# A change to a kernel

A Trainium2 kernel in raw Bass. Each change is traced through the code before it is run; then its result is given, and at the end why.

## The inputs

From the reference program:

~~~python
D_MODEL = 1024
BATCH = 1
SEQ = 1024
DEPTH = 2
N_A_LAYERS = DEPTH // 2
N_B_LAYERS = DEPTH - N_A_LAYERS
RET_HEADS = 4
RET_QK_DIM = D_MODEL // RET_HEADS
RET_V_DIM = 2 * D_MODEL // RET_HEADS
RET_CHUNK = 128
ROPE_BASE = 10000.0
SWA_HEADS = 16
SWA_KV_HEADS = 4
SWA_GROUP = SWA_HEADS // SWA_KV_HEADS
SWA_HEAD_DIM = 64
WINDOW = 128
BLOCK = WINDOW
REL_BUCKETS = 32
REL_MAX_DIST = 128
D_FF = 2816
CONV_WIDTH = 3
NORM_EPS = 1e-6
kernel_name = "yoco_retention_swa_sink_hybrid"
_drawn_inputs = setup_inputs
def setup_inputs(seed: int = 0) -> dict:
    key = jax.random.key(seed)
    ks = jax.random.split(key, 24)
    D, F = D_MODEL, D_FF
    nrm = lambda k, shape, s: jax.random.normal(k, shape, jnp.float32) * s
    ret_in_cols = 2 * RET_HEADS * RET_QK_DIM + 2 * RET_HEADS * RET_V_DIM
    return {
        "x": nrm(ks[0], (BATCH, SEQ, D), 1.0),
        "c": nrm(ks[1], (BATCH, D), 1.0),
        "norm_g": 1.0 + nrm(ks[2], (DEPTH, 4, D), 0.05),
        "ada_w": nrm(ks[3], (DEPTH, D, 6 * D), 0.1 * D ** -0.5),
        "ada_b": nrm(ks[4], (DEPTH, 6 * D), 0.01),
        "ret_w_in": nrm(ks[5], (N_A_LAYERS, D, ret_in_cols), D ** -0.5),
        "ret_w_out": nrm(ks[6], (N_A_LAYERS, RET_HEADS * RET_V_DIM, D), (RET_HEADS * RET_V_DIM) ** -0.5),
        "kv_norm_g": 1.0 + nrm(ks[7], (D,), 0.05),
        "kv_ada_w": nrm(ks[8], (D, 2 * D), 0.1 * D ** -0.5),
        "kv_ada_b": nrm(ks[9], (2 * D,), 0.01),
        "kv_w": nrm(ks[10], (D, 2 * SWA_KV_HEADS * SWA_HEAD_DIM), D ** -0.5),
        "swa_w_q": nrm(ks[11], (N_B_LAYERS, D, SWA_HEADS * SWA_HEAD_DIM), D ** -0.5),
        "swa_w_o": nrm(ks[12], (N_B_LAYERS, SWA_HEADS * SWA_HEAD_DIM, D), (SWA_HEADS * SWA_HEAD_DIM) ** -0.5),
        "swa_sinks": nrm(ks[13], (N_B_LAYERS, SWA_HEADS), 0.5),
        "rel_bias": nrm(ks[14], (REL_BUCKETS, SWA_HEADS), 0.5),
        "ffn_w_up": nrm(ks[15], (DEPTH, D, 2 * F), D ** -0.5),
        "ffn_conv_w": nrm(ks[16], (DEPTH, CONV_WIDTH, 2 * F), CONV_WIDTH ** -0.5),
        "ffn_conv_b": nrm(ks[17], (DEPTH, 2 * F), 0.01),
        "ffn_w_down": nrm(ks[18], (DEPTH, F, D), F ** -0.5),
    }
def setup_inputs(seed=0):
    import zlib
    import numpy as np
    out = dict(_drawn_inputs(seed))
    spreads = {}
    factors = {'swa_sinks': 8.0, 'ffn_conv_b': 4.106}
    for name, (base, spread) in spreads.items():
        noise = np.random.default_rng([zlib.crc32(name.encode()), seed]).standard_normal(out[name].shape)
        drawn = base * np.exp(spread * noise) if base else spread * noise
        out[name] = __import__('jax').numpy.asarray(drawn.astype(out[name].dtype))
    for name, factor in factors.items():
        out[name] = (out[name] * factor).astype(out[name].dtype)
    return out
~~~

## The kernel

This version passes the check below. Parts that the changes do not touch are left out, as marked.

~~~python
import math
from contextlib import ExitStack
import numpy as np
import concourse.bass as bass
from concourse import mybir
F32 = mybir.dt.float32
F32R = mybir.dt.float32r
ACT = mybir.ActivationFunctionType
ALU = mybir.AluOpType
AX = mybir.AxisListType
P = 128
D = 1024
S = 1024
KT = D // P
TT = S // P
HALF = 512
RH = 4
DK = D // RH
DV = 2 * D // RH
CH = 128
NC = S // CH
# ... lines 22 to 27 left out
FT = FF // P
# ... lines 29 to 31 left out
NVEC = 14
M_SH_M0, M_SC_M0, M_GT_M0, M_SH_F0, M_SC_F0, M_GT_F0, M_SH_KV, M_SC_KV = range(8)
M_SH_M1, M_SC_M1, M_GT_M1, M_SH_F1, M_SC_F1, M_GT_F1 = range(8, 14)
RET_SLOTS = 16
RET_UPS = 12
RET_ENTRIES = RET_SLOTS + 3 * KT
FFN_SLOTS = 6 * NG
KV_SLOTS = 4
SWA_SLOTS = 4
N_FFN0 = RET_SLOTS * RH
N_KV = N_FFN0 + FFN_SLOTS
N_SWA = N_KV + KV_SLOTS
N_FFN1 = N_SWA + SWA_SLOTS * KVH
N_SLOTS = N_FFN1 + FFN_SLOTS
U_FFN0 = RET_UPS * RH
U_KV = U_FFN0 + 4 * NG
U_SWA = U_KV + KV_SLOTS
U_FFN1 = U_SWA + 2 * KVH
ADA_UNITS = {0: 4, 1: 4, 3: 4, 4: 4, 6: 8}
RET_LOCAL = [j + sum(n for a, n in ADA_UNITS.items() if a < j) for j in range(RET_SLOTS)]
RET_FIRST = 3
D_FFN0 = 4 * RH
D_SWA = D_FFN0 + 2 * NG
D_FFN1 = D_SWA + 2 * KVH
# ... lines 56 to 63 stand in the diff
C_CB = C_CW + 2 * 3 * 2 * FT
N_COLS = C_CB + 2 * 2 * FT
T_XI = 0
T_GINV = T_XI + RH * CH
T_ZETA = T_GINV + RH
T_GC = T_ZETA + RH
T_TRI = T_GC + RH
T_ID = T_TRI + CH
T_ONES = T_ID + P
# ... lines 73 to 79 stand in the diff
    ctx = ExitStack()
    with ctx:
        offset = [nc.sbuf_base + (-nc.sbuf_base) % 32]
        def put(name, cols, dt=F32, at=None):
            where = offset[0] if at is None else at
            t = nc.alloc_sbuf_tensor_at(name, [P, cols], dt, offset=where)
            if at is None:
                offset[0] += 4 * cols + (-4 * cols) % 32
            return t, where
# ... lines 89 to 91 left out
        first = put("first", N_FIRST * 1024, at=h_at)[0].ap().rearrange("p (e c) -> p e c", e=N_FIRST)
        y_acc = put("y_acc", TT * D)[0].ap().rearrange("p (t d) -> p t d", t=TT)
# ... lines 94 to 96 left out
        qk = put("qk", 4 * S, at=g_at)[0].ap().rearrange("p (f s) -> p f s", f=4)
        turned = put("turned", 2 * 1024, at=g_at + 4 * 2 * S)[0].ap().rearrange("p (r c) -> p r c", r=2)
        raw = put("raw", 2 * 1024)[0].ap().rearrange("p (r c) -> p r c", r=2)
        W_hi = put("W_hi", 2 * 1024, F32R)[0].ap().rearrange("p (r c) -> p r c", r=2)
        W_lo = put("W_lo", 2 * 1024, F32R)[0].ap().rearrange("p (r c) -> p r c", r=2)
        scr = put("scratch", 4 * 1024)[0].ap().rearrange("p (f s) -> p f s", f=4)
        state = put("state", 2 * 1024)[0].ap().rearrange("p (r c) -> p r c", r=2)
# ... lines 104 to 109 stand in the diff
        ms = put("ms", 2 * TT)[0].ap()
        rs = put("rs", 2 * TT)[0].ap()
        small = put("small", 64)[0].ap()
# ... lines 113 to 119 stand in the diff
        on = put("on", 2 * DV)[0].ap().rearrange("p (r c) -> p r c", r=2)
        assert offset[0] <= nc.sbuf_usable_end, offset[0]
        offset[0] = shared_at
        qT = put("qT", 2 * S)[0].ap().rearrange("p (f s) -> p f s", f=2)
        kd = state[:, 0, :]
        vtok = put("vtok", NB * KVH * HD)[0].ap().rearrange("p (b c) -> p b c", b=NB)
# ... lines 126 to 135 left out
        ones = tab[:, T_ONES:T_ONES + P]
# ... lines 137 to 142 left out
        def bank(b, n=1):
            return ps[:, 512 * b:512 * (b + n)]
        def sem(name):
            return ctx.enter_context(nc.semaphore(name))
        landed = [sem("landed0"), sem("landed1")]
        first_in = [sem(f"first_in{i}") for i in range(4)]
        first_sum = sem("first_sum")
        used = sem("used")
        w_hi = sem("w_hi")
        slot_done = sem("slot_done")
        u_free = sem("u_free")
        d_ready, d_free = sem("d_ready"), sem("d_free")
        consts, tabs_in, apart = sem("consts"), sem("tabs_in"), sem("apart")
# ... lines 156 to 163 stand in the diff
        b_sq, b_ms, b_rs, b_y, b_x, b_xn = (sem(n) for n in ("b_sq", "b_ms", "b_rs", "b_y", "b_x", "b_xn"))
        t_ready, h_tmp, h_hi, h_lo = sem("t_ready"), sem("h_tmp"), sem("h_hi"), sem("h_lo")
        rot_add = sem("rot_add")
        a_kt, a_vt, a_kv, a_s, a_m = (sem(n) for n in ("a_kt", "a_vt", "a_kv", "a_s", "a_m"))
        a_r, a_R, a_o, a_mv, a_ve, a_rs = (sem(n) for n in ("a_r", "a_R", "a_o", "a_mv", "a_ve", "a_rs"))
        a_on, a_ot, a_oe = (sem(n) for n in ("a_on", "a_ot", "a_oe"))
        g_sg, g_mul, g_hi, g_lo = (sem(n) for n in ("g_sg", "g_mul", "g_hi", "g_lo"))
        c_init = sem("c_init")
        kv_out, kv_vt, kv_vtok = sem("kv_out"), sem("kv_vt"), sem("kv_vtok")
        kd_in, bias_in, vg_in, ns_in = (sem(n) for n in ("kd_in", "bias_in", "vg_in", "ns_in"))
        r_set, r_in, r_mm, r_row, r_out = (sem(n) for n in ("r_set", "r_in", "r_mm", "r_row", "r_out"))
        s_qk, s_add, s_mx, s_ex = (sem(n) for n in ("s_qk", "s_add", "s_mx", "s_ex"))
        s_rd, s_p, s_pt, s_pa, s_pb = (sem(n) for n in ("s_rd", "s_p", "s_pt", "s_pa", "s_pb"))
        s_pv, s_oh, s_ol = (sem(n) for n in ("s_pv", "s_oh", "s_ol"))
        stream = stream_d.rearrange("e p c -> p e c")
# ... lines 179 to 182 left out
        def norm_at(layer, i):
            return C_NORM + (layer * 4 + i) * KT
        BOUNDARIES = [
# ... lines 186 to 200 left out
        def piece_landed(base, per, i, local):
            r = (base + local) % 2
            return r, 8 * per * i + 16 * ((base + local - r) // 2 + 1)
        LAST_TILES = [(0, 0), (1, 0), (0, 1), (1, 1)] + [(t, half) for t in range(2, TT) for half in range(2)]
        TILES_WITH = [1 + LAST_TILES.index((t, 1)) for t in range(TT)]
        modded = state.rearrange("p r (q c) -> p (r q) c", q=2)
        block = ctx.enter_context(nc.Block())
# ... lines 208 to 219 stand in the diff
                    sp.wait_ge(used, 2 * i + (r - 1))
                    sp.dma_start(raw[:, r:r + 1, :], stream[:, bass.ds(2 * i + r, 1), :]).then_inc(landed[r], 16)
        @block.tensor
        def _(pe):
            def weights(w, parts):
# ... lines 225 to 233 left out
            def up_ready(piece, u):
                pe.wait_ge(used, piece + 1)
# ... lines 236 to 242 left out
            def down_slot(piece, dslot, w, f0):
                pe.wait_ge(used, piece + 1)
                wh, wl = weights(w, 2)
                for t in range(TT):
# ... lines 247 to 249 left out
                    for f in range(2):
                        nc.tensor.matmul(o, G_hi[:, f0 + f, tok], wh[:, f, :], start=(f == 0), stop=False)
# ... lines 252 to 265 stand in the diff
                    pe.wait_ge(b_xn, xn_base + 4 * (half + 1))
                if turn_counts(number) + i >= 2:
                    pe.wait_ge(h_tmp, turn_counts(number) + i - 1)
                for t in range(4):
                    last = nc.tensor.transpose(bank(6 + k % 2)[:, P * t:P * (t + 1)],
                                               y_acc[:, 4 * half + t, P * k:P * (k + 1)], ident)
# ... lines 272 to 291 left out
            def last_downs(b, piece, dslot, f0, u_before):
                pe.wait_ge(used, piece + 1)
                for idx, (t, half) in enumerate(LAST_TILES):
                    if idx == 2:
                        gate_row(b, u_before)
                        pe.wait_ge(used, piece + 2)
# ... lines 298 to 306 left out
            def gate_row(b, u_before):
                pe.wait_ge(b_diag, b)
                pe.wait_ge(u_free, u_before + 2)
                for half in range(2):
# ... lines 311 to 326 stand in the diff
                if part == "turn":
                    if c > 0:
# ... lines 329 to 362 left out
                if part == "back":
                    pe.wait_ge(a_on, 8 * h + (c + 1))
                    if c > 0:
                        pe.wait_ge(a_oe, 8 * h + c)
                    for f in range(4):
                        last = nc.tensor.transpose(bank(7)[:, P * f:P * (f + 1)],
# ... lines 369 to 386 stand in the diff
                    if c < NC - 1:
                        retention_chunk(h, c + 1, "turn")
                        retention_chunk(h, c + 1, "scores")
                        retention_chunk(h, c, "state")
                    retention_chunk(h, c, "out")
                    if c > 0:
                        retention_chunk(h, c - 1, "back")
                for j in range(6, 10):
# ... lines 395 to 403 stand in the diff
                        down_slot(piece(j), 4 * h + (j - 10), j % 2, 0)
                    pe.wait_ge(g_lo, 4 * h + 4)
                    last_downs(1, piece(12), 4 * h + 2, 2, U_FFN0)
# ... lines 407 to 415 left out
            def ffn(n0, u0, d0, g0, number, b):
                def up_group(n, u, start=0):
                    for j in range(start, 4):
                        up_slot(n + (E_LATER + j), u + j, j)
                def down_group(n, dslot, group, parity):
                    pe.wait_ge(g_lo, g0 + 2 * group + 2)
                    for j in range(2):
                        down_slot(n + (E_LATER + j), dslot + j, j % 2, 2 * parity)
                first_pair(n0 + E_LATER, u0, number, b)
                up_group(n0, u0, start=2)
                with pe.Fori(0, NG // 2) as i:
                    n, u, d = n0 + 4 + 12 * i, u0 + 4 + 8 * i, d0 + 4 * i
                    up_group(n, u)
                    down_group(n + 4, d, 2 * i, 0)
                    up_group(n + 6, u + 4)
                    down_group(n + 10, d + 2, 2 * i + 1, 1)
                pe.wait_ge(g_lo, g0 + FT)
                last_downs(b + 1, n0 + (FFN_SLOTS - 2) + E_LATER, d0 + 2 * NG - 2, 0, u0 + 4 * NG)
# ... lines 434 to 509 left out
            def attention(g, last):
                n0, u0 = SWA_SLOTS * g + (N_SWA + 2), 2 * g + (U_SWA + 2)
                piece = n0 + E_LATER
                pe.wait_ge(u_free, u0 + 2)
# ... lines 514 to 545 left out
        def _(act):
            def split(n, piece, w):
                r, value = piece
                act.wait_ge(landed[r], value)
                act.wait_ge(slot_done, n + 1)
                nc.scalar.activation(W_hi[:, w, :], raw[:, r, :], ACT.Copy).then_inc(w_hi, 1)
            def sum_squares(b, of_x, t):
# ... lines 553 to 573 stand in the diff
                    half, k = i // KT, i % KT
                    act.wait_ge(h_tmp, turn_counts(number) + i + 1)
                    nc.scalar.activation(H_hi[:, k, HALF * half:HALF * (half + 1)], modded[:, i % 4, :],
                                         ACT.Copy).then_inc(h_hi, 1)
            def boundary(b, number, n, piece, d_slots, g_count):
                _, _, _, x_new, norm_g, _, _ = BOUNDARIES[b]
# ... lines 580 to 587 left out
                nc.scalar.activation(gate_sb[:, 0, :], bank(0, 2), ACT.Copy).then_inc(b_gate, 1)
                for i in range(TT + 2):
# ... lines 590 to 595 left out
                    if i >= 2:
                        t = i - 2
                        act.wait_ge(b_x, TT * (b - 1) + t + 1)
                        act.dma_start(x_new[P * t:P * (t + 1), :],
                                      scr[:, t % 4, :]).then_inc(x_out_sem[t % 4], 16)
# ... lines 601 to 606 left out
                    if i == TT and norm_g is not None:
                        turn_hi(number, range(4))
                if norm_g is not None:
                    normalise(b, TT - 1)
                    turn_hi(number, range(4, 2 * KT))
                for i in range(4):
# ... lines 613 to 630 stand in the diff
                n0 = RET_SLOTS * h + 2
                for j in range(12 if last else RET_SLOTS):
                    split(n0 + (j + 1), piece_landed(RET_FIRST, RET_ENTRIES, h, RET_LOCAL[j]), (j + 1) % 2)
                    if 3 <= j <= 6:
                        f = j - 3
                        act.wait_ge(slot_done, n0 + (j + 2))
                        if f == 0:
# ... lines 638 to 644 stand in the diff
                                nc.scalar.activation(k_sb[:, c % 2, :], bank(3)[:, 0:DK], ACT.Copy,
# ... lines 646 to 654 stand in the diff
                        f = j - 7
                        act.wait_ge(slot_done, n0 + (j + 2))
                        if f >= 2:
                            act.wait_ge(g_mul, 4 * h + f - 1)
                        nc.scalar.activation(state[:, f % 2, :], bank(2 * ((j - 1) % 2), 2),
                                             ACT.Silu).then_inc(u_free, 1)
                        act.wait_ge(g_mul, 4 * h + f + 1)
                        nc.scalar.activation(G_hi[:, f, :], scr[:, f, :], ACT.Copy).then_inc(g_hi, 1)
# ... lines 663 to 666 left out
            def ffn(layer, n0, u0, g0):
                def take(val, f, u, done, fp, buf, scratch_free=None):
                    act.wait_ge(slot_done, done)
                    if scratch_free is not None:
                        act.wait_ge(g_lo, scratch_free)
                    wcol = C_CW + (layer * 3 + 2) * 2 * FT + val * FT
                    bcol = C_CB + layer * 2 * FT + val * FT
                    act.sem_inc(apart, 1)
                    nc.scalar.activation(scr[:, 2 * fp + val, :], bank(2 * val, 2), ACT.Identity,
                                         bias=cols[:, bass.ds(f + bcol, 1)],
                                         scale=cols[:, bass.ds(f + wcol, 1)]).then_inc(c_init, 1)
                    if val:
                        act.wait_ge(u_free, u + 2)
                        nc.scalar.activation(scr[:, 2 * fp, :], scr[:, 2 * fp, :], ACT.Silu).then_inc(g_sg, 1)
                        act.wait_ge(g_mul, f + (g0 + 1))
                        nc.scalar.activation(G_hi[:, buf, :], scr[:, 2 * fp + 1, :], ACT.Copy).then_inc(g_hi, 1)
                for j in range(1, 4):
                    split(n0 + j + 1, piece_landed(n0 + E_LATER + 1, 0, 0, j), (j + 1) % 2)
                    take((j - 1) % 2, (j - 1) // 2, u0 + j - 1, n0 + j + 2, (j - 1) // 2, (j - 1) // 2)
                take(1, 1, u0 + 3, n0 + 6, 1, 1)
                with act.Fori(0, NG // 2) as i:
                    n, u = 12 * i + (n0 + 4), 8 * i + (u0 + 4)
                    for j in range(12):
                        split(n + (j + 1), piece_landed(n0 + 4 + E_LATER + 1, 12, i, j), (j + 1) % 2)
                        if j - 1 in BODY_UPS:
                            q = BODY_UPS.index(j - 1)
# ... lines 693 to 702 stand in the diff
                nc.scalar.activation(scr[:, j, :], bank(2 * (j % 2), 2), ACT.Copy).then_inc(u_free, 1)
            def split_later(n):
                split(n, piece_landed(n + E_LATER, 0, 0, 0), n % 2)
# ... lines 706 to 709 left out
            for f in range(2):
                act.dma_start(k_dram[P * f:P * (f + 1), :], scr[:, f, :]).then_inc(kv_out, 16)
            act.wait_ge(r_mm, 1)
            nc.scalar.activation(brow[0:QH, :], bank(4)[0:QH, 0:ML], ACT.Copy).then_inc(r_row, 1)
            act.wait_ge(r_row, 1)
            act.dma_start(bias_dram.rearrange("h (r m) -> h r m", m=ML),
                          brow[0:QH, :].unsqueeze(1).to_broadcast([QH, P, ML])).then_inc(r_out, 16)
# ... lines 717 to 721 left out
            for b in range(NB):
                act.wait_ge(kv_vt, b + 1)
                nc.scalar.activation(vtok[:, b, :], bank(4 + b % 2)[:, 0:2 * P], ACT.Copy).then_inc(kv_vtok, 1)
# ... lines 725 to 727 left out
            def load_keys_and_bias(g):
                for half in range(2):
                    act.dma_start(kd[HD * half:HD * (half + 1), :], k_dram[bass.ds(HD * g, HD), :]).then_inc(kd_in, 16)
                act.dma_start(bias, bias_rows[bass.ds(4 * g, 4), :, :].rearrange("h p c -> p h c")).then_inc(bias_in, 16)
            def take_q(n, i):
                act.wait_ge(slot_done, n + 3)
                nc.scalar.activation(qT[:, i, :], bank(2 * i, 2), ACT.Copy, scale=HD ** -0.5).then_inc(u_free, 1)
# ... lines 735 to 738 left out
            def attention(g, last):
# ... lines 740 to 743 left out
                for s in range(NB + 5):
                    if s < NB:
                        act.wait_ge(s_mx, NB * g + (s + 1))
                        w0 = 0 if s > 0 else BLK
                        for hd in range(4):
                            e = scr[:, s % 4, 256 * hd + w0:256 * hd + 256]
                            nc.scalar.activation(e, e, ACT.Exp, bias=stat[:, s % 4, 1, hd:hd + 1],
                                                 accum_out=stat[:, s % 4, 2, hd:hd + 1])
                        nc.scalar.activation(stat[:, s % 4, 3, :], stat[:, s % 4, 4, :], ACT.Exp).then_inc(s_ex, 1)
                    if 4 <= s < NB + 3:
                        act.wait_ge(s_pt, NB * g + (s - 2))
                        nc.scalar.activation(turned[:, (s - 3) % 2, 0:512], bank(6), ACT.Copy).then_inc(s_pa, 1)
                    if s >= 5:
                        b = s - 5
                        act.wait_ge(s_pv, NB * g + (b + 1))
                        nc.scalar.activation(G_hi[:, 0:2, BLK * b:BLK * (b + 1)],
                                             bank(4 + b % 2)[:, 0:256].rearrange("p (f s) -> p f s", f=2),
                                             ACT.Copy).then_inc(s_oh, 1)
# ... lines 762 to 775 left out
        def _(v):
            links = [0]
            def link(ins):
                links[0] += 1
                ins.then_inc(dve, 1)
                v.wait_ge(dve, links[0])
            def split(n, r, w):
# ... lines 783 to 801 stand in the diff
            def turn_tmp(number, shift, units):
                for i in units:
# ... lines 804 to 807 left out
                    nc.vector.tensor_scalar(modded[:, i % 4, :], bank(6 + k % 2),
                                            amul[:, k:k + 1], mods[:, KT * shift + k:KT * shift + k + 1],
                                            ALU.mult, ALU.add).then_inc(h_tmp, 1)
            def boundary(b, number, n, dslot):
# ... lines 812 to 817 stand in the diff
                nc.vector.tensor_tensor(gate_sb[:, 1, :].rearrange("p (k f) -> p k f", k=KT),
                                        ident.unsqueeze(1).to_broadcast([P, KT, P]),
                                        gvec.unsqueeze(2).to_broadcast([P, KT, P]), ALU.mult).then_inc(b_diag, 1)
                def add_to_residual(t):
                    v.wait_ge(b_rs, squares_done(b, False, t))
# ... lines 823 to 829 stand in the diff
                for i in range(TT):
                    for idx in range(done, TILES_WITH[i]):
                        t, half = LAST_TILES[idx]
# ... lines 833 to 837 left out
                        nc.vector.tensor_tensor(y, bank(4 + idx % 2), y, ALU.add).then_inc(d_free, 1)
# ... lines 839 to 850 left out
            def add_tile(t, half, ready, value):
                v.wait_ge(ready, value)
                y = y_acc[:, t, HALF * half:HALF * (half + 1)]
                nc.vector.tensor_tensor(y, bank(4 + t % 2), y, ALU.add).then_inc(d_free, 1)
            def down_step(n, dslot, half, others):
                others = list(others)
                for t in range(TT):
# ... lines 858 to 860 left out
                        add_tile(t, half, slot_done, n + 3)
                    if others:
# ... lines 863 to 886 stand in the diff
                x = bank(2 * part, 2)
                sin_to, cos_to = scr[:, 2 * i + part, :], qk[:, 2 * i + part, :]
                nc.vector.tensor_tensor(cos_to, x, rope[:, 0, :], ALU.mult)
                nc.vector.tensor_tensor(sin_to, x, rope[:, 1, :], ALU.mult).then_inc(u_free, 1)
            split(2, 0, 0)
            v.wait_ge(rope_in, 16)
            rotate(0, 0, 0)
# ... lines 894 to 901 stand in the diff
                    if 10 <= j < 14:
                        down_step(n0 + j, 4 * h + (j - 10), j % 2, [next_split])
                    else:
                        next_split()
                    if j <= 2:
# ... lines 907 to 919 stand in the diff
                                                           tab[:, bass.ds(h + T_GINV, 1)], tri,
                                                           ALU.mult, ALU.mult).then_inc(a_m, 1)
                        masked(0)
                        for c in range(NC):
                            if c < NC - 1:
# ... lines 925 to 929 left out
                                else:
                                    v.wait_ge(a_R, 7 * h + c)
                                    nc.vector.scalar_tensor_tensor(new, state[:, c % 2, :],
                                                                   tab[:, bass.ds(h + T_GC, 1)], bank(0, 2),
                                                                   ALU.mult, ALU.add).then_inc(a_R, 1)
# ... lines 935 to 937 left out
                            v.sem_inc(apart, 1)
                            nc.vector.bn_aggr(mv[:, c % 2, :], bn6).then_inc(a_mv, 1)
                            v.wait_ge(a_rs, 8 * h + (c + 1))
                            nc.vector.tensor_scalar(on[:, c % 2, :], bank(4 + c % 2), mv[:, c % 2, 0:1],
                                                    rv[:, c % 2:c % 2 + 1], ALU.subtract, ALU.mult).then_inc(a_on, 1)
# ... lines 943 to 947 left out
            def ffn(layer, n0, u0, d0, zero):
                c0 = 2 * FT * layer
                def conv(val, f, q, fp):
                    dst, src = scr[:, 2 * fp + val, :], bank(2 * val, 2)
                    col = C_CW + layer * 3 * 2 * FT + val * FT
                    def one_back():
                        v.wait_ge(c_init, q + (c0 + 1))
                        nc.vector.scalar_tensor_tensor(dst[:, 1:], src[:, :S - 1],
                                                       cols[:, bass.ds(f + (col + 2 * FT), 1)], dst[:, 1:],
                                                       ALU.mult, ALU.add).then_inc(conv_mid, 1)
                    def two_back():
                        v.wait_ge(conv_mid, q + (c0 + 1))
                        nc.vector.scalar_tensor_tensor(dst[:, 2:], src[:, :S - 2],
                                                       cols[:, bass.ds(f + col, 1)], dst[:, 2:],
                                                       ALU.mult, ALU.add).then_inc(u_free, 1)
                    return [one_back, two_back]
                def run(steps):
                    for step in steps:
                        step()
                for j in range(1, 4):
                    split(n0 + j + 1, (j + 1) % 2, (j + 1) % 2)
                    run(conv((j - 1) % 2, (j - 1) // 2, j - 1, (j - 1) // 2))
                run(conv(1, 1, 3, 1))
                v.wait_ge(y_zero, zero)
                with v.Fori(0, NG // 2) as i:
                    n = 12 * i + (n0 + 4)
                    for j in range(12):
                        work = [lambda: split(n + (j + 1), (j + 1) % 2, (j + 1) % 2)]
                        if j - 1 in BODY_UPS:
                            q = BODY_UPS.index(j - 1)
                            work += conv(q % 2, 4 * i + (2 + q // 2), 8 * i + (4 + q), (q // 2) % 2)
                        if j in BODY_UPS:
                            run(work)
                        else:
                            dslot = 4 * i + (d0 + (j - 4 if j < 6 else j - 8))
                            down_step(n + j, dslot, j % 2, work)
# ... lines 984 to 1045 left out
        def _(gp):
            def root_mean_squares(b, part):
# ... lines 1048 to 1052 left out
                for of_x, t in {"all": order, "first": order[:-1], "last": order[-1:]}[part]:
                    col, count = t + TT * of_x, squares_done(b, of_x, t)
# ... lines 1055 to 1079 left out
            with gp.Fori(0, RH) as h:
                u0 = RET_UPS * h
# ... lines 1082 to 1098 left out
                for f in range(4):
                    gp.wait_ge(u_free, u0 + (8 + f + 3))
                    gp.tensor_tensor(scr[:, f, :], scr[:, f, :], state[:, f % 2, :], ALU.mult).then_inc(g_mul, 1)
# ... lines 1102 to 1106 left out
            gp.dma_start(nsink, sinks_d.to_broadcast([P, QH])).then_inc(ns_in, 16)
            def ffn(layer, u0, g0):
                def tile(f, u, fp, buf):
                    gp.wait_ge(g_sg, f + (FT * layer + 1))
                    gp.wait_ge(u_free, u + 3)
                    m = scr[:, 2 * fp + 1, :]
                    gp.tensor_tensor(m, m, scr[:, 2 * fp, :], ALU.mult).then_inc(g_mul, 1)
                    gp.wait_ge(g_hi, f + (g0 + 1))
                    gp.tensor_tensor(G_lo[:, buf, :], m, G_hi[:, buf, :].bitcast(F32),
                                     ALU.subtract).then_inc(g_lo, 1)
                for f in range(2):
                    tile(f, u0 + 2 * f + 1, f, f)
                with gp.Fori(0, NG // 2) as i:
                    for q in range(4):
                        tile(4 * i + (2 + q), 8 * i + (u0 + 4 + 2 * q + 1), q % 2, (2 + q) % 4)
# ... lines 1122 to 1125 left out
            with gp.Fori(0, KVH) as g:
                gp.wait_ge(slot_done, SWA_SLOTS * g + (N_SWA + 2))
                gp.tensor_copy(vg, vtok[:, :, bass.ds(HD * g, HD)]).then_inc(vg_in, 1)
                for s in range(NB):
# ... lines 1130 to 1132 left out
                    gp.tensor_tensor(e, e, stat[:, s % 4, 5, :].unsqueeze(2).to_broadcast([P, 4, 256 - w0]),
                                     ALU.mult).then_inc(s_p, 1)
# ... lines 1135 to 1163 left out
def _up(w, f):
    return w[:, f].reshape(KT, P, P).transpose(1, 0, 2).reshape(P, 1024)
# ... lines 1166 to 1172 stand in the diff
    win, wout = a["ret_w_in"][0], a["ret_w_out"][0]
    slots = []
    for h in range(RH + 1):
        if h > 0:
            slots += [_down(wout, 4 * (h - 1) + 2 * g, half) for g in range(2) for half in range(2)]
        if h < RH:
# ... lines 1179 to 1181 left out
    def ffn(layer):
        up, down, made = a["ffn_w_up"][layer], a["ffn_w_down"][layer], []
        def ups(g):
            return [_up(up, slice(P * (f + FT * val), P * (f + FT * val + 1))) for f in (2 * g, 2 * g + 1)
                    for val in range(2)]
        def downs(g):
            return [_down(down, 2 * g, half) for half in range(2)]
        made += ups(0)
        for g in range(1, NG):
            made += ups(g) + downs(g - 1)
        return made + downs(NG - 1)
# ... lines 1193 to 1205 left out
    first, units = units[:N_FIRST], units[N_FIRST:]
    pieces, slots = slots[:RET_FIRST], slots[RET_FIRST:]
    for h in range(RH):
        for j in range(RET_SLOTS if h < RH - 1 else RET_SLOTS - 2):
            pieces.append(slots.pop(0))
            pieces += units[:ADA_UNITS.get(j, 0)]
            units = units[ADA_UNITS.get(j, 0):]
    pieces += slots
# ... lines 1214 to 1220 stand in the diff
    import concourse.bacc as bacc
    from concourse.bass_utils import run_bass_kernel_spmd
    a = {name: np.asarray(value) for name, value in inputs.items()}
# ... lines 1224 to 1230 stand in the diff
    args = [nc.dram_tensor(f"in_{name}", value.shape, mybir.dt.from_np(value.dtype), kind="ExternalInput").ap()
            for name, value in arrays.items()]
    out = nc.dram_tensor("out", (S, D), F32, kind="ExternalOutput").ap()
    trunk(nc, *args, out)
    run = run_bass_kernel_spmd(nc, [{f"in_{name}": value for name, value in arrays.items()}], core_ids=[0])
    return run.results[0]["out"].reshape(1, S, D)
~~~

## The check

Each version is built for the chip and then run in the instruction-level simulator with its race detector on. The run must end, and the outputs must be finite and agree with the reference within bounds. A version can fail by a data race, a semaphore race, a deadlock, NaN or inf, wrong values, a read of memory that it has not written, or a refusal by the build. The simulator fills memory that was never written with NaN and refuses most reads of bytes that still belong to an earlier tile. The race detector takes semaphore waits and drains, with what follows from them, as order. Queue order serves between TensorE's matmuls and transposes, except in the row-tile case below; on another engine it does not order a compute instruction's write after an earlier compute instruction's read, whatever the distance. It also counts as data races, when nothing orders them, two engines on one PSUM bank and 32-partition quadrant, reads included; two matmuls from different row tiles of one tiling mode into one bank and quadrant; and two Pool instructions in which different Q7 cores both read or both write the same 16 partitions, the cores being counted from each operand's start partition. A wait on an engine's compute instruction covers its earlier compute instructions. Most reads of SBUF or PSUM bytes last written under another tensor's name are refused, padding included.

## Change 1, to the kernel above

~~~diff
--- before.py
+++ after.py
@@ -56,8 +56,7 @@
 N_FIRST = 2 * KT
 E_LATER = (NVEC - 2) * KT
 N_ENTRIES = N_SLOTS + E_LATER
-C_C = 0
-C_ADAB = C_C + KT
+C_ADAB = 0
 C_NORM = C_ADAB + NVEC * KT
 C_KVN = C_NORM + 8 * KT
 C_CW = C_KVN + KT
@@ -73,7 +72,7 @@
 N_TAB = T_ONES + P
 BODY_UPS = (0, 1, 2, 3, 6, 7, 8, 9)
 ML = 384
-def trunk(nc, x_in, cols_d, first_d, stream_d, sinks_d, rel_d, rope_d, tab_d, hot_d, out):
+def trunk(nc, x_in, c_d, cols_d, first_d, stream_d, sinks_d, rel_d, rope_d, tab_d, hot_d, out):
     x_mid = [nc.dram_tensor(f"x_mid{i}", (S, D), F32).ap() for i in range(3)]
     k_dram = nc.dram_tensor("k_dram", (2 * P, S), F32).ap()
     bias_dram = nc.dram_tensor("bias_dram", (QH, P * ML), F32).ap()
@@ -104,6 +103,7 @@
         cols = put("cols", N_COLS)[0].ap()
         tab = put("tab", N_TAB)[0].ap()
         mods = put("mods", NVEC * KT)[0].ap()
+        ada_sum = put("ada_sum", KT)[0].ap()
         amul = put("amul", KT)[0].ap()
         gvec = put("gvec", KT)[0].ap()
         ssq = put("ssq", 2 * TT)[0].ap()
@@ -113,7 +113,7 @@
         shared_at = offset[0]
         rope = put("rope", 2 * S)[0].ap().rearrange("p (r s) -> p r s", r=2)
         gate_sb = put("gate", 2 * S, at=shared_at)[0].ap().rearrange("p (r s) -> p r s", r=2)
-        acc = put("acc", 1024)[0].ap()
+        c_row = put("c_row", D)[0].ap()
         v_sb = put("v_sb", 2 * DV)[0].ap().rearrange("p (r c) -> p r c", r=2)
         k_sb = put("k_sb", 2 * DK)[0].ap().rearrange("p (r c) -> p r c", r=2)
         sm = put("sm", 2 * CH)[0].ap().rearrange("p (r c) -> p r c", r=2)
@@ -156,8 +156,9 @@
         rope_in = sem("rope_in")
         dve, rd_link, mx_link = sem("dve"), sem("rd_link"), sem("mx_link")
         a_bn, conv_mid = sem("a_bn"), sem("conv_mid")
-        ada_red, ada_out = sem("ada_red"), sem("ada_out")
+        ada_out = sem("ada_out")
         y_zero = sem("y_zero")
+        x_first = [sem(f"x_first{t}") for t in range(TT)]
         x_in_sem = [sem(f"x_in{i}") for i in range(4)]
         x_out_sem = [sem(f"x_out{i}") for i in range(4)]
         b_diag, b_row, b_gate = sem("b_diag"), sem("b_row"), sem("b_gate")
@@ -208,12 +209,14 @@
         @block.sync
         def _(sp):
             for t in range(4):
-                sp.dma_start(scr[:, t, :], x_in[P * t:P * (t + 1), :]).then_inc(x_in_sem[t], 16)
+                sp.dma_start(y_acc[:, t, :], x_in[P * t:P * (t + 1), :]).then_inc(x_first[t], 16)
             for i in range(4):
                 part = slice(N_FIRST // 4 * i, N_FIRST // 4 * (i + 1))
                 sp.dma_start(first[:, part, :], first_units[:, part, :]).then_inc(first_in[i], 16)
             for e in range(2):
                 sp.dma_start(raw[:, e, :], stream[:, e, :]).then_inc(landed[e], 16)
+            for t in range(4, TT):
+                sp.dma_start(y_acc[:, t, :], x_in[P * t:P * (t + 1), :]).then_inc(x_first[t], 16)
             sp.dma_start(rope, rope_d).then_inc(rope_in, 16)
             with sp.Fori(1, N_ENTRIES // 2) as i:
                 for r in range(2):
@@ -252,14 +255,6 @@
                         nc.tensor.matmul(o, G_hi[:, f0 + f, tok], wl[:, f, :], start=False, stop=False)
                         last = nc.tensor.matmul(o, G_lo[:, f0 + f, tok], wh[:, f, :], start=False, stop=(f == 1))
                     last.then_inc(d_ready if t < TT - 1 else slot_done, 1)
-            def ada_reduce(v, piece):
-                pe.wait_ge(used, piece + 1)
-                if not isinstance(v, int) or v > 0:
-                    pe.wait_ge(ada_out, v)
-                for k in range(KT):
-                    last = nc.tensor.matmul(bank(7)[:, k:k + 1], acc[:, P * k:P * (k + 1)], ones[:, 0:1],
-                                            start=True, stop=True)
-                last.then_inc(ada_red, 1)
             def turn(number, i, xn_base):
                 half, k = i // KT, i % KT
                 if k == 0:
@@ -311,16 +306,7 @@
                     last = nc.tensor.matmul(bank(half), ones, gate_sb[:, 1, HALF * half:HALF * (half + 1)],
                                             start=True, stop=True)
                 last.then_inc(b_row, 1)
-            pe.wait_ge(tabs_in, 32)
-            for vec, sums in enumerate((acc, state[:, 1, :])):
-                pe.wait_ge(first_sum, KT * (vec + 1))
-                if vec:
-                    pe.wait_ge(ada_out, vec)
-                for k in range(KT):
-                    last = nc.tensor.matmul(bank(7)[:, k:k + 1], sums[:, P * k:P * (k + 1)], ones[:, 0:1],
-                                            start=True, stop=True)
-                last.then_inc(ada_red, 1)
-            pe.wait_ge(ada_out, 2)
+            pe.wait_ge(tabs_in, 48)
             first_pair(0, 0, 0, 0)
             def retention_chunk(h, c, part):
                 tok = slice(CH * c, CH * (c + 1))
@@ -369,18 +355,14 @@
                                                    on[:, c % 2, P * f:P * (f + 1)], ident)
                     last.then_inc(a_ot, 1)
             def retention_head(h, last):
-                u0, v0 = RET_UPS * h + 2, 3 * h + 2
+                u0 = RET_UPS * h + 2
                 def piece(j):
                     return RET_ENTRIES * h + (RET_FIRST + (RET_LOCAL[j - 1] if j > 0 else -1))
                 for j in range(6):
                     up_slot(piece(j), u0 + j, j)
-                    if j == 2:
-                        ada_reduce(v0, piece(2) + 4)
-                ada_reduce(v0 + 1, piece(5) + 4)
                 pe.wait_ge(u_free, u0 + 8)
                 pe.wait_ge(rot_add, 5 * h + 5)
                 pe.wait_ge(d_free, 4 * TT * h + 2)
-                pe.wait_ge(ada_out, v0 + 2)
                 retention_chunk(h, 0, "turn")
                 retention_chunk(h, 0, "scores")
                 for c in range(NC):
@@ -395,9 +377,6 @@
                     up_slot(piece(j), u0 + j, j)
                     if j == 6:
                         retention_chunk(h, NC - 1, "back")
-                    if j == 7:
-                        pe.wait_ge(a_oe, 8 * h + 8)
-                        ada_reduce(v0 + 2, piece(7) + 8)
                 if last:
                     pe.wait_ge(g_lo, 4 * h + 2)
                     for j in range(10, 12):
@@ -553,21 +532,20 @@
                 count = squares_done(b, of_x, t)
                 if count > 1:
                     act.wait_ge(b_sq, count - 1)
-                src, col = (scr[:, t % 4, :], TT + t) if of_x else (y_acc[:, t, :], t)
+                src, col = (scr[:, t % 4, :] if b > 0 else y_acc[:, t, :], TT + t) if of_x else (y_acc[:, t, :], t)
                 nc.scalar.activation(bank(4 if of_x and t >= 6 else 2, 2), src, ACT.Square,
                                      accum_out=ssq[:, col:col + 1]).then_inc(b_sq, 1)
             def load_x(b, t):
                 act.dma_start(scr[:, t % 4, :],
                               BOUNDARIES[b][2][P * t:P * (t + 1), :]).then_inc(x_in_sem[t % 4], 16)
             def load_next(b, old):
-                if b > 0:
-                    act.wait_ge(x_out_sem[old], 16 * (2 * (b - 1) + 1))
+                act.wait_ge(x_out_sem[old], 16 * (2 * (b - 1) + 1))
                 if BOUNDARIES[b][4] is not None:
                     act.wait_ge(b_xn, TT * b + old + 1)
                 load_x(b, old + 4)
             def normalise(b, t):
                 act.wait_ge(b_rs, squares_done(b, True, t))
-                nc.scalar.activation(y_acc[:, t, :], scr[:, t % 4, :], ACT.Copy,
+                nc.scalar.activation(y_acc[:, t, :], scr[:, t % 4, :] if b > 0 else y_acc[:, t, :], ACT.Copy,
                                      scale=rs[:, TT + t:TT + t + 1]).then_inc(b_xn, 1)
             def turn_hi(number, units):
                 for i in units:
@@ -613,18 +591,16 @@
                     act.wait_ge(x_out_sem[i], 16 * 2 * b)
             act.dma_start(cols, cols_d).then_inc(tabs_in, 16)
             act.dma_start(tab, tab_d).then_inc(tabs_in, 16)
-            act.wait_ge(tabs_in, 32)
-            nc.scalar.activation(small[:, 32:32 + KT], cols[:, C_C:C_C + KT], ACT.Silu).then_inc(consts, 1)
-            for t in range(TT + 1):
-                if t < TT:
-                    act.wait_ge(x_in_sem[t % 4], 16 * (t // 4 + 1))
-                    sum_squares(0, True, t)
-                if t > 0:
-                    normalise(0, t - 1)
-                if 2 <= t < 6:
-                    load_next(0, t - 2)
-            for n in range(2):
-                split(n, piece_landed(n, 0, 0, 0), n)
+            act.dma_start(c_row, c_d.to_broadcast([P, D])).then_inc(tabs_in, 16)
+            act.wait_ge(tabs_in, 48)
+            nc.scalar.activation(c_row, c_row, ACT.Silu).then_inc(consts, 1)
+            for t in range(TT):
+                if t == 4:
+                    for n in range(2):
+                        split(n, piece_landed(n, 0, 0, 0), n)
+                act.wait_ge(x_first[t], 16)
+                sum_squares(0, True, t)
+                normalise(0, t)
             turn_hi(0, range(2 * KT))
             split(2, piece_landed(2, 0, 0, 0), 0)
             def retention_head(h, last):
@@ -638,7 +614,7 @@
                             act.wait_ge(rot_add, 5 * h + 5)
                         nc.scalar.activation(scr[:, f, :], bank(2 * ((j - 1) % 2), 2), ACT.Copy).then_inc(u_free, 1)
                     if j == 6:
-                        for c in range(NC + 1):
+                        for c in range(NC + 2):
                             if c < NC:
                                 act.wait_ge(a_kt, 8 * h + c + 1)
                                 act.sem_inc(apart, 1)
@@ -646,9 +622,9 @@
                                                      scale=tab[:, bass.ds(h + T_ZETA, 1)]).then_inc(a_kv, 1)
                                 act.wait_ge(a_vt, 8 * h + c + 1)
                                 nc.scalar.activation(v_sb[:, c % 2, :], bank(6), ACT.Copy).then_inc(a_kv, 1)
-                            if c > 0:
-                                act.wait_ge(a_ot, 8 * h + c)
-                                nc.scalar.activation(scr[:, :, CH * (c - 1):CH * c],
+                            if c > 1:
+                                act.wait_ge(a_ot, 8 * h + (c - 1))
+                                nc.scalar.activation(scr[:, :, CH * (c - 2):CH * (c - 1)],
                                                      bank(7).rearrange("p (f s) -> p f s", f=4),
                                                      ACT.Copy).then_inc(a_oe, 1)
                     if 7 <= j <= 10:
@@ -693,10 +669,10 @@
                             f = 4 * i + (2 + q // 2)
                             take(q % 2, f, u + q, n + (j + 2), (q // 2) % 2, (2 + q // 2) % 4,
                                  f + (g0 - 1) if q % 2 == 0 else None)
+            ffn(0, N_FFN0, U_FFN0, 4 * RH)
             act.wait_ge(r_set, 1)
             act.dma_start(rel[0:32, :], rel_d).then_inc(r_in, 16)
             act.dma_start(hot[0:33, :], hot_d).then_inc(r_in, 16)
-            ffn(0, N_FFN0, U_FFN0, 4 * RH)
             boundary(2, 2, N_KV - 2, N_KV - 2 + E_LATER, D_SWA, 4 * RH + FT)
             def take_kv(j):
                 act.wait_ge(slot_done, N_KV + j + 3)
@@ -783,19 +759,17 @@
                 v.wait_ge(w_hi, n + 1)
                 nc.vector.tensor_tensor(W_lo[:, w, :], raw[:, r, :], W_hi[:, w, :].bitcast(F32),
                                         ALU.subtract).then_inc(used, 1)
-            def ada_unit(k, piece, before):
+            def weighted_sum(weights, out):
+                return nc.vector.scalar_tensor_tensor(weights, weights, 1.0, c_row, ALU.mult, ALU.mult, accum_out=out)
+            def ada_unit(k, piece):
                 r, value = piece
                 v.wait_ge(landed[r], value)
-                c_k = small[:, 32 + k:33 + k]
-                if k == 0:
-                    nc.vector.tensor_scalar(acc, raw[:, r, :], c_k, None, ALU.mult).then_inc(used, 1)
-                else:
-                    v.wait_ge(used, before)
-                    nc.vector.scalar_tensor_tensor(acc, raw[:, r, :], c_k, acc, ALU.mult, ALU.add).then_inc(used, 1)
-            def ada_column(vec):
-                v.wait_ge(ada_red, vec + 1)
-                nc.vector.tensor_tensor(mods[:, bass.ds(KT * vec, KT)], bank(7)[:, 0:KT],
+                weighted_sum(raw[:, r, :], ada_sum[:, k:k + 1]).then_inc(used, 1)
+            def ada_column(vec, piece):
+                v.wait_ge(used, piece + 1)
+                nc.vector.tensor_tensor(mods[:, bass.ds(KT * vec, KT)], ada_sum,
                                         cols[:, bass.ds(KT * vec + C_ADAB, KT)], ALU.add).then_inc(ada_out, 1)
+                v.wait_ge(ada_out, vec - 1)
             def gain(dst, scale, g_col):
                 return nc.vector.scalar_tensor_tensor(dst, mods[:, KT * scale:KT * (scale + 1)], 1.0,
                                                       cols[:, g_col:g_col + KT], ALU.add, ALU.mult)
@@ -812,6 +786,7 @@
                 norm_y, gate, _, _, norm_g, scale, shift = BOUNDARIES[b]
                 if b != 3:
                     split(n + 1, (n + 1) % 2, 1)
+                v.wait_ge(ada_out, NVEC - 2)
                 if norm_g is not None:
                     link(gain(amul, scale, norm_g))
                 link(gain(gvec, gate, norm_y))
@@ -823,7 +798,7 @@
                     nc.vector.scalar_tensor_tensor(y_acc[:, t, :], y_acc[:, t, :], rs[:, t:t + 1],
                                                    gate_sb[:, 0, :], ALU.mult, ALU.mult).then_inc(b_y, 1)
                     v.wait_ge(b_y, TT * (b - 1) + t + 1)
-                    v.wait_ge(x_in_sem[t % 4], 16 * (2 * b + t // 4 + 1))
+                    v.wait_ge(x_in_sem[t % 4], 16 * (2 * (b - 1) + t // 4 + 1))
                     nc.vector.tensor_tensor(scr[:, t % 4, :], scr[:, t % 4, :], y_acc[:, t, :],
                                             ALU.add).then_inc(b_x, 1)
                 done = 0
@@ -863,24 +838,15 @@
                         others.pop(0)()
             v.wait_ge(consts, 1)
             for e in range(N_FIRST):
-                vec, k = e // KT, e % KT
                 if e % 4 == 0:
                     v.wait_ge(first_in[e // 4], 16)
-                sums, c_k = (acc, state[:, 1, :])[vec], small[:, 32 + k:33 + k]
-                if k == 0:
-                    nc.vector.tensor_scalar(sums, first[:, e, :], c_k, None, ALU.mult).then_inc(first_sum, 1)
-                else:
-                    v.wait_ge(first_sum, e)
-                    nc.vector.scalar_tensor_tensor(sums, first[:, e, :], c_k, sums, ALU.mult,
-                                                   ALU.add).then_inc(first_sum, 1)
-            for vec in range(2):
-                v.wait_ge(ada_red, vec + 1)
-                link(nc.vector.tensor_tensor(mods[:, KT * vec:KT * (vec + 1)], bank(7)[:, 0:KT],
-                                             cols[:, C_ADAB + KT * vec:C_ADAB + KT * (vec + 1)], ALU.add))
-                v.sem_inc(ada_out, 1)
-            link(gain(amul, M_SC_M0, norm_at(0, 0)))
+                weighted_sum(first[:, e, :], mods[:, e:e + 1]).then_inc(first_sum, 1)
             for n in range(2):
                 split(n, n, n)
+            v.wait_ge(first_sum, N_FIRST)
+            link(nc.vector.tensor_tensor(mods[:, 0:N_FIRST], mods[:, 0:N_FIRST], cols[:, C_ADAB:C_ADAB + N_FIRST],
+                                         ALU.add))
+            link(gain(amul, M_SC_M0, norm_at(0, 0)))
             turn_tmp(0, M_SH_M0, range(2 * KT))
             def rotate(n, i, part):
                 v.wait_ge(slot_done, n + 3)
@@ -894,8 +860,9 @@
             def retention_head(h, last):
                 n0, vec0 = RET_SLOTS * h + 2, 3 * h + 2
                 def next_unit(j, i, k):
-                    at = RET_LOCAL[j] + 1 + i
-                    ada_unit(k, piece_landed(RET_FIRST, RET_ENTRIES, h, at), RET_ENTRIES * h + (RET_FIRST + at))
+                    ada_unit(k, piece_landed(RET_FIRST, RET_ENTRIES, h, RET_LOCAL[j] + 1 + i))
+                def column_done(vec, j):
+                    ada_column(vec, RET_ENTRIES * h + (RET_FIRST + RET_LOCAL[j] + ADA_UNITS[j]))
                 for j in range(12 if last else RET_SLOTS):
                     def next_split():
                         split(n0 + (j + 1), (RET_FIRST + RET_LOCAL[j]) % 2, (j + 1) % 2)
@@ -907,13 +874,15 @@
                         rotate(n0 + (j - 1), (j + 1) // 2, (j + 1) % 2)
                     if j == 15:
                         rotate(n0 + 14, 0, 0)
-                    if j in (3, 7):
-                        ada_column(vec0 + (0 if j == 3 else 2))
+                    if j == 3:
+                        column_done(vec0, 1)
+                    if j == 7:
+                        column_done(vec0 + 2, 6)
                     if j in (0, 1, 3, 4):
                         for i in range(4):
                             next_unit(j, i, i + 4 * (j in (1, 4)))
                     if j == 6:
-                        ada_column(vec0 + 1)
+                        column_done(vec0 + 1, 4)
                         def masked(c):
                             v.wait_ge(a_s, 8 * h + (c + 1))
                             nc.vector.scalar_tensor_tensor(sm[:, c % 2, :], bank(2)[:, 0:CH],
@@ -1166,7 +1135,7 @@
 def _down(w, f, half):
     return w[P * f:P * (f + 2), HALF * half:HALF * (half + 1)].reshape(2, P, HALF).transpose(1, 0, 2).reshape(P, 1024)
 def _ada(w, v, k):
-    return w[P * k:P * (k + 1), D * v:D * (v + 1)]
+    return w[:, D * v + P * k:D * v + P * (k + 1)].T
 def _stream(a):
     vectors = [(a["ada_w"][0], v) for v in range(6)] + [(a["kv_ada_w"], v) for v in range(2)] \
         + [(a["ada_w"][1], v) for v in range(6)]
@@ -1214,7 +1183,7 @@
     assert len(pieces) == N_ENTRIES and not units
     return np.stack(first), np.stack(pieces)
 def _columns(a):
-    vectors = [a["c"].reshape(-1), a["ada_b"][0], a["kv_ada_b"], a["ada_b"][1], a["norm_g"].reshape(-1), a["kv_norm_g"],
+    vectors = [a["ada_b"][0], a["kv_ada_b"], a["ada_b"][1], a["norm_g"].reshape(-1), a["kv_norm_g"],
                a["ffn_conv_w"].reshape(-1), a["ffn_conv_b"].reshape(-1)]
     return np.ascontiguousarray(np.concatenate(vectors).reshape(N_COLS, P).T)
 def kernel(**inputs):
@@ -1224,7 +1193,7 @@
     rope, tab, hot = _tables()
     first, stream = _stream(a)
     arrays = {
-        "x": np.ascontiguousarray(a["x"][0]), "cols": _columns(a), "first": first, "stream": stream,
+        "x": np.ascontiguousarray(a["x"][0]), "c": a["c"], "cols": _columns(a), "first": first, "stream": stream,
         "sinks": a["swa_sinks"], "rel": a["rel_bias"], "rope": rope, "tab": tab, "hot": hot,
     }
     nc = bacc.Bacc("TRN2", target_bir_lowering=False, num_devices=1)
~~~

### Trace

1. The diff, in order.
- Column layout: `C_C` goes and `C_ADAB = 0`.
- `trunk` gains `c_d`; SBUF gains `ada_sum` (8 columns), and `acc` becomes `c_row`, the same 1024 columns.
- Semaphores: `ada_red` goes, `x_first[0..7]` come.
- SP: x is loaded into `y_acc`, not `scr`.
- PE: `ada_reduce`, the first reductions and their waits on `ada_out` and `a_oe` go; `tabs_in` becomes 48.
- ACT: sources for boundary 0, the `load_next` guard, the `c_row` load and Silu, the order of the first splits, the copy of `bank(7)` one chunk later, the rel/hot loads after `ffn(0)`.
- DVE: `weighted_sum` with `accum_out`, `ada_column`, an `ada_out` wait in `boundary`, the `x_in_sem` count, startup order.
- Host: `_ada` transposed, `_columns` without c, `c` passed.

2. Arithmetic and layout. `_ada` now gives `w[:, D*v+P*k : ...].T`, shape [128, 1024]: partition p is output column P*k+p, the free axis is the input index. `weighted_sum` forms weights*1.0*`c_row` and sums along the free axis, so column k receives the whole dot product for that output. `mods[:, KT*vec+k]` wants that value. `first` entry e = 8*vec+k goes to `mods[:, e:e+1]`, which matches. `_columns` loses 8 columns and so does `N_COLS`; the bias starts at 0. Closed.

3. Who writes `c_row`? A broadcast DMA raises `tabs_in` with the `cols` and `tab` DMAs, three times 16. ACT waits 48, applies Silu in place, raises `consts`; DVE does `v.wait_ge(consts, 1)` before its first read. PE also waits 48, so no printed wait is at the ambiguous 32. A broadcast source of a DMA is allowed. `c_row` lies after rope, outside `gate_sb`, which takes the 2*S columns of rope. Growth is 32 bytes, so no space sum is needed.

4. Operand legality of `weighted_sum`. All operands are fp32 SBUF on 128 partitions, with the output equal to the first input element for element. The Trainium skill page on VectorE says `tensor_tensor`-like two-tensor operations use both read ports; an exact in-place overlap in a two-source operation is not split into halves, so no element is read after being overwritten. The accumulator output is fp32.

5. Does the in-place write to `raw` race with the refill? Unit: `v.wait_ge(landed[r], value)`, then the write with `.then_inc(used, 1)`. SP refills entry 2*i+r after `used` reaches 2*i+r-1, that is, after the entry two earlier is finished. Entry 2 (r=0, i=1) waits for 1, entry 3 for 2. Units add one to `used` as before, so numbering holds. The write to `first` is followed by `turn_tmp`; ACT writes `H_hi` only after `h_tmp`, which covers those earlier DVE instructions. No race.

6. `ada_column` counts. Head 0: `vec0 = 2`. j=0 and j=1 fill columns 0–3 and 4–7. At j=3, `column_done(2, 1)` waits `used` for `RET_FIRST + RET_LOCAL[1] + 4`, plus one: the last unit after slot 1 is at `RET_LOCAL[1]+1+3`. Right. It raises `ada_out` to 1, then waits vec-1 = 1. Only then do the units of j=3 overwrite `ada_sum`. At j=6, vec 3: value 2, wait 2. At j=7, vec 4: `ADA_UNITS[6]` = 8, value 3, wait 3. Head 2 starts at vec 8: value 7, wait 7. Head 3 ends at vec 13: value 12, and `boundary` waits `NVEC - 2` = 12. The last head runs j to 11, so 3, 6 and 7 are all reached. The placement of the eight units of j=6 is in left-out lines, unchanged; their entries follow slot j=6.

7. Startup sums: `first_sum` reaches 16, DVE waits 16, adds the bias under `link`, then `link(gain(...))`. Reads after writes on DVE are covered by semaphores. Later columns write `mods` from 16 on, and `turn_tmp(0)` reads only the first 16.

8. x in `y_acc`. Each tile has its own semaphore, waited for 16. `sum_squares` reads `y_acc[:, t]`, then `normalise` overwrites it after `b_rs`, which the Pool code gives after the square; the Square output to banks 2–3 or 4–5 waits on the preceding `b_sq`. Could waiting on tile t at once deadlock? `boundary` already calls `normalise(b, TT - 1)` with no square after it, so the root needs no later square. Lines 1048–1052 are left out.

9. Splits at t==4: they need `landed` and `slot_done` 1 and 2. SP issues these loads without any wait. The initial `slot_done` increments are left out. In the old order too the splits preceded every `turn_hi`, and four `b_xn` are now given before them, enough for the first half of the turn. DVE splits before `turn_tmp`, as before. No cycle shows.

10. `x_in_sem`: SP no longer adds the two increments of boundary 0. Boundary 1, t=0 now wants 16*(0+0+1)=16, t=4 wants 32; boundary 2 wants 48 and 64. `load_x` runs only for b≥1, twice per semaphore per boundary. Consistent.

11. Chunk loop. PE issues turn1, state0, out0; then turn2, state1, out1, back0. ACT at c=2 takes turn2 and then back0; back1 wants `a_oe` 1, given there. ACT at c=8 takes back6; at c=9 back7, which PE issues after `up_slot(piece(6))`; that slot's split precedes ACT's loop. Is `k_sb[c%2]` still in use by state c-2? `a_kt` for c comes from turn c, issued after state c-2 and out c-2, and matmuls complete in order. No deadlock, no overwrite.

12. Bank 7 without `pe.wait_ge(a_oe, 8h+8)`: back0 of the next head has no `a_oe` wait. Before it stands `pe.wait_ge(u_free, u0 + 8)`, 12*(h+1)+10; the preceding head's ACT gate copies come after its `a_oe` copies in ACT's queue and must be counted. So it is covered. For head 0 the earlier reader of bank 7 is `turn_tmp`, before split(2), and PE waits `used` from later DVE work.

13. The rel/hot loads after `ffn(0)`: ACT itself waits for `r_mm` only after boundary 2. PE's wait for `r_in` and Pool's `r_set` are left out, so a cycle there cannot be formed or excluded from print.

14. Forecast: no fault was found. The riskiest new access is the reuse of `ada_sum` by the next units, closed by `v.wait_ge(ada_out, vec - 1)`; the removed bank 7 wait is closed by `u_free`. What remains open is in the left-out lines of step 13 and the Pool root code. A pass is expected.

Verdict before the run: it passes the check (chance of passing: 77 in 100).

### Result

The version passed the check.

## Why change 1 passed

A near version failed with a semaphore race:

~~~text
SemaphoreRace: Activation (I-6204) waits for semaphore $124 x_in0 >= 16, which can be met by SP (I-90) (incremented it to 16) and also by SP (I-100) (incremented it to 32): on hardware the wait may pass after either.
~~~

From that version to this one:

~~~diff
--- before.py
+++ after.py
@@ -159,4 +159,5 @@
         ada_out = sem("ada_out")
         y_zero = sem("y_zero")
+        x_first = [sem(f"x_first{t}") for t in range(TT)]
         x_in_sem = [sem(f"x_in{i}") for i in range(4)]
         x_out_sem = [sem(f"x_out{i}") for i in range(4)]
@@ -209,5 +210,5 @@
         def _(sp):
             for t in range(4):
-                sp.dma_start(y_acc[:, t, :], x_in[P * t:P * (t + 1), :]).then_inc(x_in_sem[t], 16)
+                sp.dma_start(y_acc[:, t, :], x_in[P * t:P * (t + 1), :]).then_inc(x_first[t], 16)
             for i in range(4):
                 part = slice(N_FIRST // 4 * i, N_FIRST // 4 * (i + 1))
@@ -216,5 +217,5 @@
                 sp.dma_start(raw[:, e, :], stream[:, e, :]).then_inc(landed[e], 16)
             for t in range(4, TT):
-                sp.dma_start(y_acc[:, t, :], x_in[P * t:P * (t + 1), :]).then_inc(x_in_sem[t % 4], 16)
+                sp.dma_start(y_acc[:, t, :], x_in[P * t:P * (t + 1), :]).then_inc(x_first[t], 16)
             sp.dma_start(rope, rope_d).then_inc(rope_in, 16)
             with sp.Fori(1, N_ENTRIES // 2) as i:
@@ -598,5 +599,5 @@
                     for n in range(2):
                         split(n, piece_landed(n, 0, 0, 0), n)
-                act.wait_ge(x_in_sem[t % 4], 16 * (t // 4 + 1))
+                act.wait_ge(x_first[t], 16)
                 sum_squares(0, True, t)
                 normalise(0, t)
@@ -769,4 +770,5 @@
                 nc.vector.tensor_tensor(mods[:, bass.ds(KT * vec, KT)], ada_sum,
                                         cols[:, bass.ds(KT * vec + C_ADAB, KT)], ALU.add).then_inc(ada_out, 1)
+                v.wait_ge(ada_out, vec - 1)
             def gain(dst, scale, g_col):
                 return nc.vector.scalar_tensor_tensor(dst, mods[:, KT * scale:KT * (scale + 1)], 1.0,
@@ -797,5 +799,5 @@
                                                    gate_sb[:, 0, :], ALU.mult, ALU.mult).then_inc(b_y, 1)
                     v.wait_ge(b_y, TT * (b - 1) + t + 1)
-                    v.wait_ge(x_in_sem[t % 4], 16 * (2 * b + t // 4 + 1))
+                    v.wait_ge(x_in_sem[t % 4], 16 * (2 * (b - 1) + t // 4 + 1))
                     nc.vector.tensor_tensor(scr[:, t % 4, :], scr[:, t % 4, :], y_acc[:, t, :],
                                             ALU.add).then_inc(b_x, 1)
~~~

The easiest place to break was loading all of x up front. SP issues tiles 0–3 and then tiles 4–7 with no wait between, so tiles 0 and 4 can be in flight together. In the near version both raised `x_in_sem[0]`, and ACT waited `16 * (t // 4 + 1)`. The message names that: ACT's wait for `x_in0 >= 16` can be met by SP I-90, which takes it to 16, or I-100, which takes it to 32; likely these are tiles 0 and 4.

`then_inc(x_first[t], 16)` with `act.wait_ge(x_first[t], 16)` gives each tile its own semaphore, so only one DMA can meet each wait. `x_in_sem` then loses its boundary 0 increments, which `16 * (2 * (b - 1) + t // 4 + 1)` matches.

The rule, that an increment which a wait does not count but which could fill its count must be ordered after the wait or after the increments that it counts, fits the message. The Trainium skill's DMA page agrees: parts of two DMAs sharing a semaphore can fill a count before the first has landed, so the near version could read stale x on a chip (not run).

Before change 1 the semaphores were shared too, but `load_next(0, t - 2)` issued tile 4 on ACT after ACT's own wait for tile 0.

The trace in hindsight. Step 8 decided it, with "Each tile has its own semaphore, waited for 16", and step 10 recounted `x_in_sem` correctly: 16 and 32 at boundary 1, 48 and 64 at boundary 2. Step 8 did not say that a shared semaphore would race. Step 6's counts hold: head 3 ends at vec 13, value 12, equal to `NVEC - 2`. Two side remarks are false, though neither changes the outcome. Step 3 says "Growth is 32 bytes", but `cols` loses the 8 columns that `ada_sum` adds, so the net growth is zero. Step 10 says that SP added both boundary 0 increments of `x_in_sem`, but SP gave one per semaphore and ACT's `load_next(0, t - 2)` gave the other. Step 8 leaned on left-out lines 1048–1052, step 9 on the unprinted first `slot_done` increments, step 6 on the placement of the j=6 units, step 13 on the waits around `r_in` and `r_set`; step 10's two loads per boundary also rest partly on left-out lines. The pass settles those doubts for the simulator only.

To carry over. When loads that were issued only after a consumer's wait are moved up front, check whether two now in flight raise one semaphore on which a wait counts only one of them; if so, give each its own, then recount every later wait on the old one.
